# A change to a kernel

A Trainium2 kernel in raw Bass for eight cores. Each change is traced through the code before it is run; then its result is given, and at the end why.

## The inputs

From the reference program:

~~~python
D_MODEL = 2048
BATCH = 4
SEQ = 4096
DEPTH = 1
POOL_WIDTH = D_MODEL // 2
POOL_WINDOWS = (2, 4, 8, 16)
N_POOL_GROUPS = len(POOL_WINDOWS)
POOL_GROUP = POOL_WIDTH // N_POOL_GROUPS
CONV_WIDTH = D_MODEL // 2
CONV_KERNEL = 31
D_FF = ((8 * D_MODEL // 3 + 255) // 256) * 256
N_BRANCHES = 2
IN_WIDTH = POOL_WIDTH + 2 * CONV_WIDTH + N_BRANCHES * D_MODEL
FFN_RESIDUAL_WEIGHT = 0.5
EPS = 1e-6
kernel_name = "gated_pool_conformer_macaron_block"
def setup_inputs(seed: int = 0) -> dict:
    key = jax.random.key(seed)
    ks = jax.random.split(key, 24)
    f32 = jnp.float32
    def nrm(k, shape, fan_in, scale=1.0):
        return (jax.random.normal(k, shape, f32) * (scale * fan_in ** -0.5)).astype(f32)
    def gain(k, shape):
        return (1.0 + 0.02 * jax.random.normal(k, shape, f32)).astype(f32)
    L = DEPTH
    return {
        "x": jax.random.normal(ks[0], (BATCH, SEQ, D_MODEL), f32),
        "ffn1_norm": gain(ks[1], (L, D_MODEL)),
        "ffn1_w_in": nrm(ks[2], (L, D_MODEL, 2 * D_FF), D_MODEL),
        "ffn1_w_out": nrm(ks[3], (L, D_FF, D_MODEL), D_FF),
        "mix_norm": gain(ks[4], (L, D_MODEL)),
        "w_in": nrm(ks[5], (L, D_MODEL, IN_WIDTH), D_MODEL),
        "b_in": (0.02 * jax.random.normal(ks[6], (L, IN_WIDTH), f32)).astype(f32),
        "pool_w_grp": nrm(ks[7], (L, N_POOL_GROUPS, POOL_GROUP, POOL_GROUP), POOL_GROUP),
        "pool_scale": gain(ks[8], (L, POOL_WIDTH)),
        "pool_w_proj": nrm(ks[9], (L, POOL_WIDTH, D_MODEL), POOL_WIDTH),
        "conv_dw": nrm(ks[10], (L, CONV_KERNEL, CONV_WIDTH), CONV_KERNEL),
        "conv_b": (0.02 * jax.random.normal(ks[11], (L, CONV_WIDTH), f32)).astype(f32),
        "conv_ln_g": gain(ks[12], (L, CONV_WIDTH)),
        "conv_ln_b": (0.02 * jax.random.normal(ks[13], (L, CONV_WIDTH), f32)).astype(f32),
        "conv_w_proj": nrm(ks[14], (L, CONV_WIDTH, D_MODEL), CONV_WIDTH),
        "w_out": nrm(ks[15], (L, D_MODEL, D_MODEL), D_MODEL),
        "ffn2_norm": gain(ks[16], (L, D_MODEL)),
        "ffn2_w_in": nrm(ks[17], (L, D_MODEL, 2 * D_FF), D_MODEL),
        "ffn2_w_out": nrm(ks[18], (L, D_FF, D_MODEL), D_FF),
        "final_norm": gain(ks[19], (D_MODEL,)),
    }
~~~

## The kernel

This version passes the check below. Parts that the changes do not touch are left out, as marked.

~~~python
from contextlib import ExitStack
import numpy as np
import concourse.bass as bass
import concourse.mybir as mybir
from concourse.bass_utils import run_bass_kernel_spmd
F32 = mybir.dt.float32
BF16 = mybir.dt.bfloat16
AF = mybir.ActivationFunctionType
ALU = mybir.AluOpType
D = 2048
DFF = 5632
NKD = D // 128
NKF = DFF // 128
SEQ = 4096
BATCH = 4
TOK_CORE = 2048
T = 1024
HALO = 32
WCOL = T + HALO
NT = TOK_CORE // T
POOLW = 1024
CONVW = 1024
KCONV = 31
INW = POOLW + 2 * CONVW + 2 * D
EPS = 1e-6
RING = 4
NBANK = 8
PE, ACT, DVE, POOL, SP = "tensor", "scalar", "vector", "gpsimd", "sync"
ENGS = (PE, ACT, DVE, POOL, SP)
# ... lines 30 to 32 left out
C_NF = C_N3 + NKD
C_BIN = C_NF + NKD
C_PSC = C_BIN + INW // 128
C_CVB = C_PSC + 8
C_LNG = C_CVB + 8
C_LNB = C_LNG + 8
C_CVK = C_LNB + 8
C_MASK = C_CVK + 8 * KCONV
C_EPS = C_MASK + 1
C_INVC = C_EPS + 1
NCST = C_INVC + 4 * HALO
class Buf:
    __slots__ = ("name", "w", "r")
    def __init__(self, name):
        self.name = name
        self.w = None
        self.r = []
class Prog:
    def __init__(self, nc, stack, dry=False):
        self.nc = nc
        self.stack = stack
        self.dry = dry
        self.q = {e: [] for e in ENGS}
        self.sems = {}
        self.cnt = {}
        self.seen = {e: {} for e in ENGS}
        for e in ENGS:
            self.newsem(e)
        self.n_ops = 0
    def newsem(self, key):
        if not self.dry:
            self.sems[key] = self.stack.enter_context(self.nc.semaphore("s_" + str(key)))
        self.cnt[key] = 0
        return key
    def _deps(self, eng, reads, writes):
        need = {}
        def add(tok, raw):
            if tok is None:
                return
            key, val, teng = tok
            if teng == eng and key == eng and eng == PE:
                return
            if need.get(key, 0) < val:
                need[key] = val
# ... lines 77 to 83 left out
        for key, val in need.items():
# ... lines 85 to 87 left out
        return out
    def op(self, eng, fn, reads=(), writes=(), semkey=None, incval=1):
        if self.dry:
            return None
        waits = self._deps(eng, reads, writes)
        key = semkey if semkey is not None else eng
        self.cnt[key] += incval
        tok = (key, self.cnt[key], eng)
        sems = self.sems
        sem = sems[key]
        def emit(e, waits=waits, fn=fn, sem=sem, incval=incval):
            for k, v in waits:
                e.wait_ge(sems[k], v)
            fn(e).then_inc(sem, incval)
        self.q[eng].append(emit)
        self.n_ops += 1
        for b in writes:
            b.w = tok
            b.r = []
        for b in reads:
            b.r.append(tok)
        return tok
    def wait_for(self, eng, bufs):
        if self.dry:
            return
        waits = self._deps(eng, bufs, ())
        sems = self.sems
        def emit(e, waits=waits):
            for k, v in waits:
                e.wait_ge(sems[k], v)
        self.q[eng].append(emit)
    def emit_all(self):
        with self.nc.Block() as block:
            for ename in ENGS:
                lst = self.q[ename]
                if not lst:
                    continue
                def body(e, lst=lst):
                    for f in lst:
                        f(e)
                getattr(block, ename)(body)
THIRDS = [(0, 352), (352, 704), (704, 1056)]
HALVES = [(32, 544), (544, 1056)]
PG = 528
NPG = NKF
class WStream:
    def __init__(self, P, ring):
        self.P = P
        self.ring = ring
        self.n = 0
        self.bufs = [Buf(f"ring{i}") for i in range(RING)]
        self.semk = [P.newsem(f"ring{i}") for i in range(RING)]
        self.early = []
    def get(self, wt, k0, nk, c0, gate=()):
        if self.early:
            return self.early.pop(0)
        s = self.n % RING
        self.n += 1
        src = wt[k0 * 128:(k0 + nk) * 128, c0:c0 + 256].rearrange("(kc p) c -> p kc c", p=128)
        dst = self.ring[s]
        self.P.op(POOL, lambda e, dst=dst, src=src, nk=nk: e.dma_start(out=dst[:, 0:nk, :], in_=src),
                  reads=list(gate), writes=[self.bufs[s]], semkey=self.semk[s], incval=16)
        return s
def emit_program(nc, st, dr):
    P = Prog(nc, st)
    def sb(name, shape, dt):
        return st.enter_context(nc.sbuf_tensor(name, shape, dt))
    H = sb("H", [128, NKD, WCOL], BF16)
    BIG = sb("BIG", [128, NPG * PG], F32)
    SG = sb("SG", [128, 8 * PG], F32)
    CST = sb("CST", [128, NCST], F32)
    ONES = sb("ONES", [128, 128], F32)
    NTMP = 4
    TMP = [sb(f"TMP{i}", [128, WCOL], F32) for i in range(NTMP)]
    RS = sb("RS", [128, WCOL], F32)
    ACC = sb("ACC", [128, WCOL], F32)
    ACC2 = sb("ACC2", [128, WCOL], F32)
    GH = sb("GH", [128, 8, HALO], F32)
    UH = sb("UH", [128, 8, 16], F32)
    ring = [sb(f"ring{i}", [128, 16, 256], BF16) for i in range(RING)]
    banks = [st.enter_context(nc.psum_tensor(f"bank{i}", [128, 512], F32)) for i in range(NBANK)]
    W = WStream(P, ring)
    ACTB = BIG[:].bitcast(BF16).rearrange("p (c w) -> p c w", w=WCOL)
    GC = BIG[:, 0:20 * PG].rearrange("p (c w) -> p c w", w=WCOL)
    SGBF = SG[:].bitcast(BF16).rearrange("p (c w) -> p c w", w=WCOL)
    XS = SG[:].rearrange("p (c w) -> p c w", w=WCOL)
    XHV = H[:].rearrange("p c w -> p (c w)").bitcast(F32).rearrange("p (c w) -> p c w", w=WCOL)
    BIGX = BIG[:].rearrange("p (c w) -> p c w", w=WCOL)
# ... lines 176 to 179 left out
    b_CST, b_ONES = Buf("CST"), Buf("ONES")
    SEGB = [0, 352, 368, 512, 544, 704, 880, 1024, 1056]
    b_RSs = [Buf(f"RS{q}") for q in range(len(SEGB) - 1)]
    b_ACCs = [Buf(f"ACCs{q}") for q in range(len(SEGB) - 1)]
    b_ACC2, b_GH, b_UH = Buf("ACC2"), Buf("GH"), Buf("UH")
    b_ACC = b_ACCs
    b_bank = [Buf(f"bank{i}") for i in range(NBANK)]
    def seg(bufs, lo, hi):
        return [b for q, b in enumerate(bufs) if SEGB[q] < hi and SEGB[q + 1] > lo]
    def rsb(lo, hi):
        return seg(b_RSs, lo, hi)
    def gcb(s):
        return [pg[2 * s], pg[2 * s + 1]]
    def xsb(s):
        return [sgp[2 * s], sgp[2 * s + 1]]
    def merged(j):
        return ACTB[:, 20 + j, :]
    def pld(j):
        return ACTB[:, 36 + j, :]
    def sgb(j):
        return SGBF[:, j, :] if j < 8 else ACTB[:, 28 + j, :]
    def sgb_b(j):
        return [sgp[j]] if j < 8 else [pg[28 + j]]
    def uslot(s):
        return BIG[:, (20 + 4 * s) * PG:(24 + 4 * s) * PG].rearrange("p (c w) -> p c w", w=WCOL)
    def uslot_b(s):
        return pg[20 + 4 * s:24 + 4 * s]
    def ptile(s):
        return BIG[:, (28 + 4 * s) * PG:(32 + 4 * s) * PG].rearrange("p (c w) -> p c w", w=WCOL)
    def ptile_b(s):
        return pg[28 + 4 * s:32 + 4 * s]
    CNPG = [12, 13, 14, 15, 16, 17, 18, 19]
    CSLOT = [8, 9, 0, 1, 2, 3, 4, 5]
    state = {"bank": 0, "tmp": 0, "pe": 0.0, "tm": (0.0, 0.0)}
    held = set()
    def nbank():
        i = state["bank"]
        while i in held:
            i = (i + 1) % NBANK
        state["bank"] = (i + 1) % NBANK
        return i
    def ntmp():
        i = state["tmp"]
        state["tmp"] = (i + 1) % NTMP
        return i
    def cst(c):
        return CST[:, c:c + 1]
    def tl(pieces, i):
        if len(pieces) == 3:
            return pieces[i]
        return (i * 528, i * 528 + 512)
    def tlb(t, pieces, i):
        if len(pieces) == 3:
            return b_T[t][2 * i:2 * i + 2]
        return b_T[t][3 * i:3 * i + 3]
    P.op(SP, lambda e: e.dma_start(out=CST[:], in_=dr["cst"]), writes=[b_CST], semkey=P.newsem("cload"), incval=16)
    P.op(DVE, lambda e: e.memset(ONES[:], 1.0), writes=[b_ONES])
    xT, outT = dr["xT"], dr["outT"]
    dx = {k: [Buf(f"{k}_{j}") for j in range(NKD)] for k in ("x2", "x3", "x4")}
    b_out = [Buf(f"out{j}") for j in range(NKD)]
    sem_slot = {}
    def slot_sem(kind, s):
        if (kind, s) not in sem_slot:
            sem_slot[(kind, s)] = P.newsem(f"{kind}{s}")
        return sem_slot[(kind, s)]
    def load(dst, dst_b, src, src_b, key):
        P.op(SP, lambda e: e.dma_start(out=dst, in_=src), reads=src_b, writes=dst_b, semkey=key, incval=16)
    def rows(t, j):
        return t[j * 128:(j + 1) * 128, :]
    def mm_group(dsts, s, kb, nk, nkc, m, rhs, pieces):
        def mm(e):
            ins = None
            for kc in range(nk):
                k = kb + kc
                for (lo, hi), d in zip(pieces, dsts):
                    ins = e.matmul(banks[d][:, 0:hi - lo], ring[s][:, kc, m * 128:(m + 1) * 128], rhs(k)[:, lo:hi],
                                   start=(k == 0), stop=(k == nkc - 1))
            return ins
        return mm
    def proj(wt, nkc, c0, rhs, rb, pieces, stream=False, order=None, mid=None):
        dst = [[nbank() for _ in pieces] for m in range(2)]
        step = sum(max(hi - lo, 60) / 2400.0 + 0.0022 for lo, hi in pieces)
        for kb in range(0, nkc, 16):
            nk = min(16, nkc - kb)
            s = W.get(wt, kb, nk, c0)
            if stream:
                ks = order if order is not None else list(range(nk))
                for q, kc in enumerate(ks):
                    def mm(e, s=s, kc=kc, q=q):
                        ins = None
                        for m in range(2):
                            for (lo, hi), d in zip(pieces, dst[m]):
                                ins = e.matmul(banks[d][:, 0:hi - lo], ring[s][:, kc, m * 128:(m + 1) * 128],
                                               rhs(kc)[:, lo:hi], start=(q == 0), stop=(q == nkc - 1))
                        return ins
                    P.op(PE, mm, reads=[W.bufs[s]] + rb(kc), writes=[b_bank[d] for m in range(2) for d in dst[m]])
                    if mid is not None and q in mid:
                        mid[q](dst)
                state["pe"] += 2 * nk * step
                state["tm"] = (state["pe"], state["pe"])
            else:
                deps = [b for k in range(kb, kb + nk) for b in rb(k)]
                tm = []
                for m in range(2):
                    P.op(PE, mm_group(dst[m], s, kb, nk, nkc, m, rhs, pieces), reads=[W.bufs[s]] + deps,
                         writes=[b_bank[d] for d in dst[m]])
                    state["pe"] += nk * step
                    tm.append(state["pe"])
                state["tm"] = tuple(tm)
        return dst
    def rhs_H(k):
        return H[:, k, :]
    def hb(k):
        return [b_H[k]]
    class Finish:
        def __init__(self, acc, b_acc, n, dst, b_dst, lo0):
            self.acc, self.b_acc, self.n, self.dst, self.b_dst, self.lo0 = acc, b_acc, n, dst, b_dst, lo0
            self.at = []
        def mm(self, lo, hi, bnk, off):
            P.op(PE, lambda e: e.matmul(banks[bnk][:, off:off + hi - lo], ONES[:], self.acc[:, lo:hi],
                                        start=True, stop=True),
                 reads=self.b_acc + [b_ONES], writes=[b_bank[bnk]])
            self.at.append((lo, hi, bnk, off))
        def main(self):
            if self.lo0 == 0:
                pcs = [(0, 512), (512, 1024)]
            else:
                pcs = HALVES
            for lo, hi in pcs:
                self.mm(lo, hi, nbank(), 0)
        def rest(self, bnk):
            if self.lo0 == 0:
                self.mm(1024, 1056, bnk, 352)
        def root(self, p0, p1):
            cuts = [0, 352, 512, 704, 1024, 1056] if self.lo0 == 0 else [32, 288, 544, 800, 1056]
            for lo, hi in zip(cuts, cuts[1:]) if p0 == self.lo0 else ():
                a, z, bnk, off = next(q for q in self.at if q[0] <= lo and hi <= q[1])
                b_d = seg(self.b_dst, lo, hi)
                P.op(ACT, lambda e, lo=lo, hi=hi, bnk=bnk, o=off + lo - a: e.activation(
                    out=self.dst[:, lo:hi], in_=banks[bnk][:, o:o + hi - lo], func=AF.Sqrt, bias=cst(C_EPS),
                    scale=1.0 / self.n), reads=[b_bank[bnk], b_CST], writes=b_d + ([b_bank[bnk]] if off else []))
            for lo, hi in zip(cuts, cuts[1:]):
                if lo < p0 or hi > p1:
                    continue
                b_d = seg(self.b_dst, lo, hi)
                P.op(DVE, lambda e, lo=lo, hi=hi: e.reciprocal(out=self.dst[:, lo:hi], in_=self.dst[:, lo:hi]),
                     reads=b_d, writes=b_d)
    def stats_rs(acc, b_acc, lo):
        f = Finish(acc, b_acc, D, RS, b_RSs, lo)
        return {11: lambda dst: f.main(), 15: lambda dst: f.rest(dst[0][0])}, f.root
    class Stats:
        def __init__(self, acc, b_acc, lo, cg):
            self.acc, self.b_acc, self.lo, self.cg = acc, b_acc, lo, cg
            self.k = 0
            self.first = None
            self.pend = []
        def flush(self):
            lo = self.lo
            n = WCOL - lo
            for t in self.pend:
                if self.k == 0:
                    self.first = t
                else:
                    if self.k == 1:
                        in0, in0b = TMP[self.first][:, 0:n], b_T[self.first]
                    else:
                        in0, in0b = self.acc[:, lo:WCOL], self.b_acc
                    P.op(DVE, lambda e, t=t, in0=in0: e.tensor_tensor(out=self.acc[:, lo:WCOL], in0=in0,
                                                                     in1=TMP[t][:, 0:n], op=ALU.add),
                         reads=in0b + b_T[t], writes=self.b_acc)
                self.k += 1
            self.pend = []
        def feed(self, j, x, xb, h_dve=False):
            lo = self.lo
            n = WCOL - lo
            t = ntmp()
            P.op(ACT, lambda e: e.activation(out=TMP[t][:, 0:n], in_=x[:, lo:WCOL], func=AF.Square),
                 reads=xb, writes=b_T[t])
            if self.cg is not None:
                cg = self.cg + j
                if h_dve:
                    P.op(DVE, lambda e: e.tensor_scalar(out=H[:, j, lo:WCOL], in0=x[:, lo:WCOL], scalar1=cst(cg),
                                                        scalar2=None, op0=ALU.mult),
                         reads=xb + [b_CST], writes=[b_H[j]])
                else:
                    P.op(ACT, lambda e: e.activation(out=H[:, j, lo:WCOL], in_=x[:, lo:WCOL], func=AF.Copy,
                                                     scale=cst(cg)), reads=xb + [b_CST], writes=[b_H[j]])
            self.pend.append(t)
    def ffn_in(w_in, pieces, stats0, hooks):
        for b in range(NKF // 2):
            dg = proj(w_in, NKD, b * 256, rhs_H, hb, pieces, stream=(b == 0), mid=stats0[0] if b == 0 else None)
            ts = [ntmp(), ntmp()]
            if b == 0:
                work = [(m, i) for i in range(len(pieces)) for m in range(2)]
            else:
                work = [(m, i) for m in range(2) for i in range(len(pieces))]
            for m, i in work:
                lo, hi = pieces[i]
                if b == 0 and m == 0:
                    stats0[1](lo, hi)
                a, z = tl(pieces, i)
                t = ts[m]
                tb = tlb(t, pieces, i)
                P.op(DVE, lambda e, t=t, a=a, z=z, lo=lo, hi=hi, d=dg[m][i]: e.tensor_tensor(
                    out=TMP[t][:, a:z], in0=banks[d][:, 0:hi - lo], in1=RS[:, lo:hi], op=ALU.mult),
                    reads=[b_bank[dg[m][i]]] + rsb(lo, hi), writes=tb)
                P.op(ACT, lambda e, t=t, a=a, z=z: e.activation(out=TMP[t][:, a:z], in_=TMP[t][:, a:z], func=AF.Silu),
                     reads=tb, writes=tb)
            du = proj(w_in, NKD, DFF + b * 256, rhs_H, hb, pieces)
            for m in range(2):
                for i in range(len(pieces)):
                    lo, hi = pieces[i]
                    a, z = tl(pieces, i)
                    t = ts[m]
                    tb = tlb(t, pieces, i)
                    P.op(DVE, lambda e, t=t, a=a, z=z, lo=lo, hi=hi, d=du[m][i]: e.tensor_tensor(
                        out=TMP[t][:, a:z], in0=banks[d][:, 0:hi - lo], in1=TMP[t][:, a:z], op=ALU.mult),
                        reads=[b_bank[du[m][i]]] + tb, writes=tb)
                for i in range(len(pieces)):
                    lo, hi = pieces[i]
                    a, z = tl(pieces, i)
                    t = ts[m]
                    tb = tlb(t, pieces, i)
                    j = 2 * b + m
                    P.op(DVE, lambda e, t=t, a=a, z=z, lo=lo, hi=hi, j=j: e.tensor_tensor(
                        out=ACTB[:, j, lo:hi], in0=TMP[t][:, a:z], in1=RS[:, lo:hi], op=ALU.mult),
                        reads=tb + rsb(lo, hi), writes=[pg[j]])
            if b in hooks:
                hooks[b]()
    def out_stage(wt, nkc, rhs, rb, pieces, scale, home, x_load, x_store, stats, side=None, ahead=4, stream=False):
        lo = pieces[0][0]
        for cb in range(NKD // 2):
            dy = proj(wt, nkc, cb * 256, rhs, rb, pieces, stream=stream and cb == 0)
            stats.flush()
            for m in range(2):
                j = 2 * cb + m
                x, xb, _ = home(j)
                for i, (a, z) in enumerate(pieces):
                    P.op(DVE, lambda e, x=x, a=a, z=z, d=dy[m][i]: e.scalar_tensor_tensor(
                        out=x[:, a:z], in0=banks[d][:, 0:z - a], scalar=scale, in1=x[:, a:z],
                        op0=ALU.mult, op1=ALU.add), reads=[b_bank[dy[m][i]]] + xb, writes=xb)
                stats.feed(j, x, xb)
            for m in range(2):
                x_store(2 * cb + m)
            for m in range(2):
                if 2 * cb + m + ahead < NKD:
                    x_load(2 * cb + m + ahead)
            if side is not None:
                side(cb)
        stats.flush()
    def store_to(name, home, lo=HALO):
        def f(j):
            x, xb, key = home(j)
            P.op(SP, lambda e: e.dma_start(out=rows(dr[name], j)[:, lo:WCOL], in_=x[:, lo:WCOL]), reads=xb,
                 writes=[dx[name][j]], semkey=slot_sem("st_", key), incval=16)
        return f
    def load_from(name, home, lo=HALO):
        def f(j):
            x, xb, key = home(j)
            load(x[:, lo:WCOL], xb, rows(dr[name], j)[:, lo:WCOL], [dx[name][j]], slot_sem("ld_", key))
        return f
    def load_input(ti, home, late=()):
        def f(j):
            x, xb, key = home(j)
            if ti == 0:
                load(x[:, 0:WCOL], xb, xT[j * 128:(j + 1) * 128, 0:WCOL], list(late), slot_sem("ld_", key))
            else:
                c0 = HALO + ti * T
                load(x[:, HALO:WCOL], xb, xT[j * 128:(j + 1) * 128, c0:c0 + T], [], slot_sem("ld_", key))
        return f
    def home4(j):
        s = j % 4
        return XS[:, s, :], xsb(s), f"xs{s}"
    def home2(base):
        def f(j):
            s = base + j % 2
            return XS[:, s, :], xsb(s), f"xs{s}"
        return f
    def home_last(j):
        if 4 <= j < 12:
            c = j - 4
            return XHV[:, c, :], [b_H[2 * c], b_H[2 * c + 1]], f"xh{c}"
        if j < 4:
            x, xb = [(RS[:], b_RSs), (ACC2[:], [b_ACC2]), (TMP[2][:], b_T[2]), (TMP[3][:], b_T[3])][j]
            return x, xb, f"xl{j}"
        s = j % 4
        return XS[:, s, :], xsb(s), f"xs{s}"
    def home_big(j):
        return BIGX[:, j, :], [pg[2 * j], pg[2 * j + 1]], f"xb{j}"
    def home_x2(j):
        if j >= 12:
            return home4(j)
        return BIGX[:, 10 + j, :], [pg[20 + 2 * j], pg[21 + 2 * j]], f"xb{10 + j}"
    def mixer(ti, pieces, stats0):
        first = ti == 0
        lo0 = pieces[0][0]
        cv = {"n": 0, "ready": 0, "t": 0.0}
        state["pe"] = 0.0
        def conv_op():
# ... lines 479 to 485 left out
            if i == 0:
                P.op(DVE, lambda e: e.tensor_scalar(
                    out=c[:, HALO:WCOL], in0=g[:, 2:2 + T], scalar1=cst(C_CVK + j * KCONV), scalar2=cst(C_CVB + j),
                    op0=ALU.mult, op1=ALU.add), reads=gb + [b_CST], writes=cb_)
            else:
                P.op(DVE, lambda e: e.scalar_tensor_tensor(
                    out=c[:, HALO:WCOL], in0=g[:, 2 + i:2 + i + T], scalar=cst(C_CVK + j * KCONV + i),
                    in1=c[:, HALO:WCOL], op0=ALU.mult, op1=ALU.add), reads=gb + cb_ + [b_CST], writes=cb_)
        def until(t):
            while cv["n"] < 2 * KCONV * cv["ready"] and cv["t"] + 1.3 <= t + 0.6:
                conv_op()
                cv["t"] += 1.3
            cv["t"] = max(cv["t"], t)
        def dve(cost, t):
            until(t)
            cv["t"] += cost
        def sig(b_out, out, d, n, cbias):
            P.op(ACT, lambda e: e.activation(out=out, in_=banks[d][:, 0:n], func=AF.Sigmoid, bias=cst(cbias)),
                 reads=[b_bank[d], b_CST], writes=b_out)
        ld2 = load_from("x2", home_x2, lo0)
        for j in range(12):
            ld2(j)
        ORD = [12, 13, 14, 15] + list(range(12))
        for b in range(4):
            da = proj(dr["w_in"], NKD, POOLW + b * 256, rhs_H, hb, pieces, stream=(b in (0, 2)),
                      order=ORD if b == 2 else None, mid=stats0[0] if b == 0 else None)
            tm = state["tm"]
            if b == 0:
                cv["t"] = state["pe"] + 2.0
                work = [(m, i) for i in range(len(pieces)) for m in range(2)]
            else:
                work = [(m, i) for m in range(2) for i in range(len(pieces))]
            for m, i in work:
                j = 2 * b + m
                lo, hi = pieces[i]
                if b == 0 and m == 0:
                    stats0[1](lo, hi)
                if b < 2:
                    dve(0.66, tm[m])
                    P.op(DVE, lambda e, j=j, lo=lo, hi=hi, d=da[m][i]: e.tensor_tensor(
                        out=GC[:, j, lo:hi], in0=banks[d][:, 0:hi - lo], in1=RS[:, lo:hi], op=ALU.mult),
                        reads=[b_bank[da[m][i]]] + rsb(lo, hi), writes=gcb(j))
                else:
                    P.op(ACT, lambda e, j=j, lo=lo, hi=hi, d=da[m][i]: e.activation(
                        out=GC[:, j, lo:hi], in_=banks[d][:, 0:hi - lo], func=AF.Identity, bias=cst(C_BIN + 8 + j)),
                        reads=[b_bank[da[m][i]], b_CST], writes=gcb(j))
            dg = proj(dr["w_in"], NKD, POOLW + CONVW + b * 256, rhs_H, hb, pieces, stream=(b == 1),
                      order=ORD if b == 1 else None)
            tm = state["tm"]
            def normalise(ks):
                for k in ks:
                    x, xb, _ = home_x2(k)
                    dve(1.28, tm[0] - 13.0)
                    P.op(DVE, lambda e, x=x, k=k: e.scalar_tensor_tensor(
                        out=H[:, k, lo0:WCOL], in0=x[:, lo0:WCOL], scalar=cst(C_N2 + k), in1=RS[:, lo0:WCOL],
                        op0=ALU.mult, op1=ALU.mult), reads=xb + rsb(lo0, WCOL) + [b_CST], writes=[b_H[k]])
            if b == 1:
                normalise(ORD[:10])
            ts = [ntmp(), ntmp()]
            for m in range(2):
                j = 2 * b + m
                for i, (lo, hi) in enumerate(pieces):
                    a, z = tl(pieces, i)
                    tb = tlb(ts[m], pieces, i)
                    if b < 2:
                        dve(0.65, tm[m])
                        P.op(DVE, lambda e, t=ts[m], a=a, z=z, lo=lo, hi=hi, d=dg[m][i]: e.tensor_tensor(
                            out=TMP[t][:, a:z], in0=banks[d][:, 0:hi - lo], in1=RS[:, lo:hi], op=ALU.mult),
                            reads=[b_bank[dg[m][i]]] + rsb(lo, hi), writes=tb)
                        P.op(ACT, lambda e, t=ts[m], a=a, z=z, j=j: e.activation(
                            out=TMP[t][:, a:z], in_=TMP[t][:, a:z], func=AF.Sigmoid, bias=cst(C_BIN + 16 + j)),
                            reads=tb + [b_CST], writes=tb)
                    else:
                        sig(tb, TMP[ts[m]][:, a:z], dg[m][i], hi - lo, C_BIN + 16 + j)
# ... lines 560 to 583 left out
        def pool_windows(gi, t0):
# ... lines 585 to 601 left out
            PL = ACTB[:, 36 + j0:38 + j0, :]
# ... lines 603 to 618 left out
        def pool_mix(gi):
            j0 = 2 * gi
            wt = dr["pool_w_grp"]
            dm = proj(wt[gi * 256:(gi + 1) * 256, :], 2, 0, lambda k: pld(j0 + k), lambda k: [pg[36 + j0 + k]], HALVES)
            for m in range(2):
                for i, (lo, hi) in enumerate(HALVES):
                    P.op(ACT, lambda e, m=m, lo=lo, hi=hi, d=dm[m][i]: e.activation(
                        out=pld(j0 + m)[:, lo:hi], in_=banks[d][:, 0:hi - lo], func=AF.Copy, scale=cst(C_PSC + j0 + m)),
                        reads=[b_bank[dm[m][i]], b_CST], writes=[pg[36 + j0 + m]])
# ... lines 628 to 650 left out
        def gate_a(cb):
            dga = proj(dr["w_in"], NKD, POOLW + 2 * CONVW + cb * 256, rhs_H, hb, HALVES)
            ts = [ntmp(), ntmp()]
            for m in range(2):
                j = 2 * cb + m
                for i, (lo, hi) in enumerate(HALVES):
                    a, z = tl(HALVES, i)
                    sig(tlb(ts[m], HALVES, i), TMP[ts[m]][:, a:z], dga[m][i], hi - lo, C_BIN + 24 + j)
            return ts
# ... lines 660 to 676 left out
        def cc(j):
            return GC[:, CSLOT[j], :]
        def ccb(j):
            return gcb(CSLOT[j])
        def mean_mm(js):
            for i, (lo, hi) in enumerate(HALVES):
                for j in js:
                    P.op(PE, lambda e, j=j, lo=lo, hi=hi, d=bk[i]: e.matmul(banks[d][:], ONES[:], cc(j)[:, lo:hi],
                                                                           start=(j == 0), stop=(j == 7)),
                         reads=ccb(j) + [b_ONES], writes=[b_bank[bk[i]]])
        def gate_b(cb, m, dgb):
            j = 2 * cb + m
            for i, (lo, hi) in enumerate(HALVES):
                sig(sgb_b(j), sgb(j)[:, lo:hi], dgb[m][i], hi - lo, C_BIN + 40 + j)
# ... lines 691 to 706 left out
        def gb7(m):
            P.op(PE, mm_group(dgb[m], s_gb, 0, NKD, NKD, m, rhs_H, HALVES),
                 reads=[W.bufs[s_gb]] + b_H, writes=[b_bank[d] for d in dgb[m]])
        def centre(i):
            lo, hi = HALVES[i]
            for j in range(8):
                P.op(DVE, lambda e, j=j: e.scalar_tensor_tensor(
                    out=cc(j)[:, lo:hi], in0=banks[bk[i]][:], scalar=-1.0 / CONVW, in1=cc(j)[:, lo:hi],
                    op0=ALU.mult, op1=ALU.add), reads=[b_bank[bk[i]]] + ccb(j), writes=[b_ch[j][i]])
        tsq = []
        def square(i, j):
            lo, hi = HALVES[i]
            if j % 2 == 0:
                tsq.append(ntmp())
            t = tsq[-1]
            a, z = tl(HALVES, j % 2)
            tb = tlb(t, HALVES, j % 2)
            P.op(ACT, lambda e: e.activation(out=TMP[t][:, a:z], in_=cc(j)[:, lo:hi], func=AF.Square),
                 reads=[b_ch[j][i]], writes=tb)
            return t, a, z, tb
        def sumsq(i, at):
            for j in range(8):
                t, a, z, tb = at[j]
                P.op(PE, lambda e, t=t, a=a, z=z, j=j: e.matmul(banks[sq[i]][:], ONES[:], TMP[t][:, a:z],
                                                               start=(j == 0), stop=(j == 7)),
                     reads=tb + [b_ONES], writes=[b_bank[sq[i]]])
        def root_act(i):
            lo, hi = HALVES[i]
            for lo in (lo, lo + 256):
                P.op(ACT, lambda e, lo=lo, o=lo - HALVES[i][0]: e.activation(
                    out=ACC[:, lo:lo + 256], in_=banks[sq[i]][:, o:o + 256], func=AF.Sqrt, bias=cst(C_EPS),
                    scale=1.0 / CONVW), reads=[b_bank[sq[i]], b_CST], writes=seg(b_ACCs, lo, lo + 256))
        def scale(i):
            lo, hi = HALVES[i]
            for q in (lo, lo + 256):
                b_d = seg(b_ACCs, q, q + 256)
                P.op(DVE, lambda e, q=q: e.reciprocal(out=ACC[:, q:q + 256], in_=ACC[:, q:q + 256]), reads=b_d, writes=b_d)
            for j in range(8):
                P.op(DVE, lambda e, j=j: e.tensor_tensor(out=cc(j)[:, lo:hi], in0=cc(j)[:, lo:hi], in1=ACC[:, lo:hi],
                                                         op=ALU.mult),
                     reads=[b_ch[j][i]] + seg(b_ACCs, lo, hi), writes=[b_ch[j][i]])
        CNV = [ACTB[:, 12 + j, :] for j in range(4)]
        CNV += [ACC2[:].bitcast(BF16)[:, q * WCOL:(q + 1) * WCOL] for q in range(2)]
        CNV += [RS[:].bitcast(BF16)[:, q * WCOL:(q + 1) * WCOL] for q in range(2)]
        b_own = [[pg[12 + j]] for j in range(4)] + [[b_ACC2]] * 2 + [b_RSs] * 2
        b_cn = [[Buf(f"cn{j}_{i}") for i in range(2)] for j in range(8)]
        def silu(i):
            lo, hi = HALVES[i]
            for j in range(8):
                P.op(ACT, lambda e, j=j: e.activation(out=CNV[j][:, lo:hi], in_=cc(j)[:, lo:hi], func=AF.Silu,
                                                      bias=cst(C_LNB + j), scale=cst(C_LNG + j)),
                     reads=[b_ch[j][i], b_CST] + ccb(j), writes=[b_cn[j][i]] + (b_own[j] if i == 0 and j in (0, 1, 2, 3, 4, 6) else []))
        gb7(0)
        centre(0)
# ... lines 761 to 766 left out
        root_act(0)
        scale(0)
        gate_b(7, 1, dgb)
        sumsq(1, at1)
        silu(0)
        root_act(1)
        scale(1)
        silu(1)
        held.clear()
        def bb_mm(s, cb, i, m):
            lo, hi = HALVES[i]
            d = nbank()
            def mm(e):
                ins = None
                for k in range(8):
                    ins = e.matmul(banks[d][:], ring[s][:, k, m * 128:(m + 1) * 128], CNV[k][:, lo:hi],
                                   start=(k == 0), stop=(k == 7))
                return ins
            P.op(PE, mm, reads=[W.bufs[s]] + [b_cn[k][i] for k in range(8)] + cn_all, writes=[b_bank[d]])
            return d
        def bb_out(cb, i, m, d):
            lo, hi = HALVES[i]
            j = 2 * cb + m
            t = ntmp()
            a, z = tl(HALVES, i)
            tb = tlb(t, HALVES, i)
            P.op(DVE, lambda e: e.tensor_tensor(out=TMP[t][:, a:z], in0=banks[d][:], in1=sgb(j)[:, lo:hi], op=ALU.mult),
                 reads=[b_bank[d]] + sgb_b(j), writes=tb)
            P.op(DVE, lambda e: e.tensor_tensor(out=merged(j)[:, lo:hi], in0=TMP[t][:, a:z], in1=merged(j)[:, lo:hi],
                                                op=ALU.add), reads=tb + [pg[20 + j]], writes=[pg[20 + j]])
        cn_all = [b for q in (0, 1, 2, 3) for b in [pg[12 + q]]] + [b_ACC2] + b_RSs
        for c0 in (0, 4):
            ss = [W.get(dr["conv_w_proj"], 0, 8, (c0 + q) * 256) for q in range(4)]
            order = [(q, i, m) for i in range(2) for q in range(4) for m in range(2)] if c0 == 0 else \
                [(q, i, m) for q in range(4) for m in range(2) for i in range(2)]
            for q, i, m in order:
                bb_out(c0 + q, i, m, bb_mm(ss[q], c0 + q, i, m))
        ld = load_from("x2", home4)
        for j in range(4):
            ld(j)
        sx = Stats(ACC, b_ACC, HALO, C_N3)
        out_stage(dr["w_out"], NKD, merged, lambda k: [pg[20 + k]], HALVES, 1.0, home4, ld, store_to("x3", home4), sx,
                  stream=True)
    def acts(k):
        return ACTB[:, k, :]
    def acts_b(k):
        return [pg[k]]
    def last_out(wt, ti):
        PA, PB = (HALO, 704), (704, WCOL)
        b_x = [[Buf(f"fx{j}_{p}") for p in range(2)] for j in range(NKD)]
        part = [PA, PB]
        cutsA = [(HALO, 368), (368, 704)]
        cnt = {"t": 0, "n": 0, 0: 0, 1: 0}
        pend = []
        def otmp():
            t = cnt["t"]
            cnt["t"] = 1 - t
            return t
        def add_up():
            for t, lo, hi, ps in pend:
                tb = b_T[t]
                if cnt["n"] == 0:
                    P.op(DVE, lambda e, t=t, lo=lo, hi=hi: e.tensor_copy(out=ACC[:, lo:hi], in_=TMP[t][:, lo:hi]),
                         reads=tb, writes=seg(b_ACCs, lo, hi))
                else:
                    P.op(DVE, lambda e, t=t, lo=lo, hi=hi: e.tensor_tensor(
                        out=ACC[:, lo:hi], in0=ACC[:, lo:hi], in1=TMP[t][:, lo:hi], op=ALU.add),
                        reads=tb + seg(b_ACCs, lo, hi), writes=seg(b_ACCs, lo, hi))
                cnt["n"] += 1
            pend.clear()
        def evict(j, ps, lo, hi, d):
            x, xb, _ = home_last(j)
            P.op(DVE, lambda e: e.scalar_tensor_tensor(
                out=x[:, lo:hi], in0=banks[d][:, 0:hi - lo], scalar=0.5, in1=x[:, lo:hi], op0=ALU.mult, op1=ALU.add),
                reads=[b_bank[d]] + xb, writes=[b_x[j][p] for p in ps])
        def square(j, ps, lo, hi):
            x = home_last(j)[0]
            t = otmp()
            P.op(ACT, lambda e: e.activation(out=TMP[t][:, lo:hi], in_=x[:, lo:hi], func=AF.Square),
                 reads=[b_x[j][p] for p in ps], writes=b_T[t])
            pend.append((t, lo, hi, ps))
# ... lines 848 to 855 left out
        add_up()
        def products(slots, pieces, mid=None):
            dst = [[nbank() for _ in pieces] for m in range(2)]
            for q, (s, kb, nk) in enumerate(slots):
                deps = [b for k in range(kb, kb + nk) for b in acts_b(k)]
                for m in range(2):
                    P.op(PE, mm_group(dst[m], s, kb, nk, NKF, m, acts, pieces), reads=[W.bufs[s]] + deps,
                         writes=[b_bank[d] for d in dst[m]])
                if mid is not None and q == 0:
                    mid()
            return dst
        def fetch(cb):
            return [(W.get(wt, kb, min(16, NKF - kb), cb * 256), kb, min(16, NKF - kb)) for kb in range(0, NKF, 16)]
        def settle(cb, p, dst, pieces):
            for m in range(2):
                j = 2 * cb + m
                for i, (a, z) in enumerate(pieces):
                    evict(j, (p,), a, z, dst[m][i])
                square(j, (p,), *part[p])
                add_up()
        def sums(pieces):
            at = []
            for lo, hi in pieces:
                d = nbank()
                P.op(PE, lambda e, lo=lo, hi=hi, d=d: e.matmul(banks[d][:, 0:hi - lo], ONES[:], ACC[:, lo:hi],
                                                               start=True, stop=True),
                     reads=seg(b_ACCs, lo, hi) + [b_ONES], writes=[b_bank[d]])
                at.append(d)
            return at
        def finish(p, pieces, at):
            for (lo, hi), d in zip(pieces, at):
                P.op(ACT, lambda e, lo=lo, hi=hi, d=d: e.activation(
                    out=ACC[:, lo:hi], in_=banks[d][:, 0:hi - lo], func=AF.Sqrt, bias=cst(C_EPS), scale=1.0 / D),
                    reads=[b_bank[d], b_CST], writes=seg(b_ACCs, lo, hi))
            for lo, hi in pieces:
                P.op(DVE, lambda e, lo=lo, hi=hi: e.reciprocal(out=ACC[:, lo:hi], in_=ACC[:, lo:hi]),
                     reads=seg(b_ACCs, lo, hi), writes=seg(b_ACCs, lo, hi))
            lo, hi = part[p]
            for j in range(NKD):
                x = home_last(j)[0]
                P.op(DVE, lambda e, x=x, j=j: e.scalar_tensor_tensor(
                    out=x[:, lo:hi], in0=x[:, lo:hi], scalar=cst(C_NF + j), in1=ACC[:, lo:hi],
                    op0=ALU.mult, op1=ALU.mult), reads=[b_x[j][p]] + seg(b_ACCs, lo, hi) + [b_CST], writes=[b_x[j][p]])
                ob = Buf(f"outl{j}_{p}")
                b_last.append(ob)
                P.op(SP, lambda e, x=x, j=j: e.dma_start(
                    out=outT[j * 128:(j + 1) * 128, ti * T + lo - HALO:ti * T + hi - HALO], in_=x[:, lo:hi]),
                    reads=[b_x[j][p]], writes=[ob], semkey=P.newsem(f"sl{j}_{p}"), incval=16)
        b_last = []
        pa = [(HALO, 368), (368, 704)]
        s6 = fetch(6)
        settle(6, 0, products(s6, pa), pa)
        s7 = fetch(7)
        d7 = products(s7, pa)
        settle(7, 0, d7, pa)
        box = []
        d7b = products(s7, [PB], mid=lambda: box.extend(sums(pa)))
        finish(0, pa, box)
        settle(7, 1, d7b, [PB])
        s6 = fetch(6)
        d6b = products(s6, [PB])
        settle(6, 1, d6b, [PB])
        pb = [(704, 880), (880, WCOL)]
        finish(1, pb, sums(pb))
        P.wait_for(SP, b_last + b_out)
    early = [W.get(dr["ffn1_w_in"], 0, NKD, 0)]
    for j in range(NKD):
        load_input(0, home_big, [] if j < 2 else [W.bufs[0]])(j)
    early += [W.get(dr["ffn1_w_in"], 0, NKD, c0, home_big(NKD - 1)[1]) for c0 in (DFF, 256, DFF + 256)]
    W.early = early
    s0 = Stats(ACC2, [b_ACC2], 0, C_N1)
    for j in range(NKD):
        s0.feed(j, *home_big(j)[:2], h_dve=(j % 2 == 0))
        if j % 2 == 1:
            s0.flush()
    s0.flush()
    fin = None
    for ti in range(NT):
        last = ti == NT - 1
        pieces = THIRDS if ti == 0 else HALVES
        lo = pieces[0][0]
        hooks = {}
        if fin is not None:
            hooks[0] = fin[0]
            for q in range(NKD):
                hooks[1 + q] = (lambda q=q, fin=fin: fin[1](q))
        li = load_input(ti, home4, [pg[NKF - 12]])
        def pre(li=li):
            for j in range(4):
                li(j)
        hooks[NKF // 2 - 2] = pre
        ffn_in(dr["ffn1_w_in"], pieces, stats_rs(ACC2, [b_ACC2], lo), hooks)
        sx = Stats(ACC, b_ACC, lo, C_N2)
        out_stage(dr["ffn1_w_out"], NKF, acts, acts_b, pieces, 0.5, home4, li, store_to("x2", home4, lo), sx)
        mixer(ti, pieces, stats_rs(ACC, b_ACC, lo))
        hooks = {}
        st_in = stats_rs(ACC, b_ACC, HALO)
        if not last:
            hx = home2(0)
            l3 = load_from("x3", hx)
            hn = home2(2)
            ln = load_input(ti + 1, hn)
            def pre(l3=l3, ln=ln):
                for j in range(2):
                    l3(j)
                for j in range(2):
                    ln(j)
            hooks[NKF // 2 - 2] = pre
            ffn_in(dr["ffn2_w_in"], HALVES, st_in, hooks)
            sf = Stats(ACC, b_ACC, HALO, None)
            sn = Stats(ACC2, [b_ACC2], HALO, C_N1)
            def side(cb, sn=sn, ln=ln, hn=hn):
                sn.flush()
                for m in range(2):
                    sn.feed(2 * cb + m, *hn(2 * cb + m)[:2])
                for m in range(2):
                    if 2 * cb + m + 2 < NKD:
                        ln(2 * cb + m + 2)
                if cb == 7:
                    sn.flush()
            out_stage(dr["ffn2_w_out"], NKF, acts, acts_b, HALVES, 0.5, hx, l3, store_to("x4", hx), sf, side=side, ahead=2)
            l4 = load_from("x4", home4)
            def fin_a(l4=l4):
                f = Finish(ACC, b_ACC, D, ACC, b_ACC, HALO)
                f.main()
                f.root(HALO, WCOL)
                for j in range(4):
                    l4(j)
            def fin_b(j, ti=ti, l4=l4):
                x, xb, key = home4(j)
                P.op(DVE, lambda e: e.scalar_tensor_tensor(
                    out=x[:, HALO:WCOL], in0=x[:, HALO:WCOL], scalar=cst(C_NF + j), in1=ACC[:, HALO:WCOL],
                    op0=ALU.mult, op1=ALU.mult), reads=xb + b_ACC + [b_CST], writes=xb)
                P.op(SP, lambda e: e.dma_start(out=outT[j * 128:(j + 1) * 128, ti * T:(ti + 1) * T], in_=x[:, HALO:WCOL]),
                     reads=xb, writes=[b_out[j]], semkey=slot_sem("so_", key), incval=16)
                if j + 4 < NKD:
                    l4(j + 4)
            fin = (fin_a, fin_b)
        else:
            l3 = load_from("x3", home_last)
            def pre(l3=l3):
                for j in range(12, NKD):
                    l3(j)
            hooks[NKF // 2 - 2] = pre
            ffn_in(dr["ffn2_w_in"], HALVES, st_in, hooks)
            for j in range(12):
                l3(j)
            last_out(dr["ffn2_w_out"], ti)
    P.emit_all()
    return P
def build_nc():
    nc = bass.Bass("TRN2", target_bir_lowering=False)
    ntok = NT * T
    dr = {}
    def din(name, shape):
        dr[name] = nc.dram_tensor(name, list(shape), F32, kind="ExternalInput").ap()
    din("xT", (D, HALO + ntok))
    din("cst", (128, NCST))
    din("ffn1_w_in", (D, 2 * DFF))
    din("ffn1_w_out", (DFF, D))
    din("w_in", (D, INW))
    din("pool_w_grp", (POOLW, 256))
    din("pool_w_proj", (POOLW, D))
    din("conv_w_proj", (CONVW, D))
    din("w_out", (D, D))
    din("ffn2_w_in", (D, 2 * DFF))
    din("ffn2_w_out", (DFF, D))
    dr["outT"] = nc.dram_tensor("outT", [D, ntok], F32, kind="ExternalOutput").ap()
    for k in ("x2", "x3", "x4"):
        dr[k] = nc.dram_tensor(k, [D, WCOL], F32, kind="Internal").ap()
# ... lines 1026 to 1030 left out
    def put(col, vec):
        n = vec.shape[0] // 128
        c[:, col:col + n] = vec.reshape(n, 128).T
# ... lines 1034 to 1082 left out
_NC_CACHE = {}
def kernel(**inputs):
    if "nc" not in _NC_CACHE:
        _NC_CACHE["nc"] = build_nc()
    nc = _NC_CACHE["nc"]
    maps = make_in_maps(inputs, 8)
    res = run_bass_kernel_spmd(nc, maps, core_ids=list(range(8)))
    out = np.empty((BATCH, SEQ, D), np.float32)
    for c in range(8):
        b, hf = divmod(c, 2)
        out[b, hf * TOK_CORE:(hf + 1) * TOK_CORE, :] = res.results[c]["outT"].T
    return out
~~~

## The check

Each version is built for the chip and then run in the instruction-level simulator with its race detector on. The run must end, and the outputs must be finite and agree with the reference within bounds. A version can fail by a data race, a semaphore race, a deadlock, NaN or inf, wrong values, a read of memory that it has not written, or a refusal by the build. The simulator fills memory that was never written with NaN and refuses most reads of bytes that still belong to an earlier tile.

## Change 1, to the kernel above

~~~diff
--- before.py
+++ after.py
@@ -242,8 +242,8 @@
         if (kind, s) not in sem_slot:
             sem_slot[(kind, s)] = P.newsem(f"{kind}{s}")
         return sem_slot[(kind, s)]
-    def load(dst, dst_b, src, src_b, key):
-        P.op(SP, lambda e: e.dma_start(out=dst, in_=src), reads=src_b, writes=dst_b, semkey=key, incval=16)
+    def load(dst, dst_b, src, src_b, key, eng=SP):
+        P.op(eng, lambda e: e.dma_start(out=dst, in_=src), reads=src_b, writes=dst_b, semkey=key, incval=16)
     def rows(t, j):
         return t[j * 128:(j + 1) * 128, :]
     def mm_group(dsts, s, kb, nk, nkc, m, rhs, pieces):
@@ -295,6 +295,7 @@
         def __init__(self, acc, b_acc, n, dst, b_dst, lo0):
             self.acc, self.b_acc, self.n, self.dst, self.b_dst, self.lo0 = acc, b_acc, n, dst, b_dst, lo0
             self.at = []
+            self.cuts = [0, 352, 512, 704, 1024, 1056] if lo0 == 0 else [32, 288, 544, 800, 1056]
         def mm(self, lo, hi, bnk, off):
             P.op(PE, lambda e: e.matmul(banks[bnk][:, off:off + hi - lo], ONES[:], self.acc[:, lo:hi],
                                         start=True, stop=True),
@@ -307,26 +308,23 @@
                 pcs = HALVES
             for lo, hi in pcs:
                 self.mm(lo, hi, nbank(), 0)
-        def rest(self, bnk):
+        def rest(self):
             if self.lo0 == 0:
-                self.mm(1024, 1056, bnk, 352)
-        def root(self, p0, p1):
-            cuts = [0, 352, 512, 704, 1024, 1056] if self.lo0 == 0 else [32, 288, 544, 800, 1056]
-            for lo, hi in zip(cuts, cuts[1:]) if p0 == self.lo0 else ():
+                self.mm(1024, 1056, self.at[0][2], 0)
+        def roots(self, tail):
+            for lo, hi in zip(self.cuts, self.cuts[1:]):
+                if (lo >= 1024) != tail:
+                    continue
                 a, z, bnk, off = next(q for q in self.at if q[0] <= lo and hi <= q[1])
                 b_d = seg(self.b_dst, lo, hi)
                 P.op(ACT, lambda e, lo=lo, hi=hi, bnk=bnk, o=off + lo - a: e.activation(
                     out=self.dst[:, lo:hi], in_=banks[bnk][:, o:o + hi - lo], func=AF.Sqrt, bias=cst(C_EPS),
-                    scale=1.0 / self.n), reads=[b_bank[bnk], b_CST], writes=b_d + ([b_bank[bnk]] if off else []))
-            for lo, hi in zip(cuts, cuts[1:]):
-                if lo < p0 or hi > p1:
-                    continue
-                b_d = seg(self.b_dst, lo, hi)
+                    scale=1.0 / self.n), reads=[b_bank[bnk], b_CST], writes=b_d)
                 P.op(DVE, lambda e, lo=lo, hi=hi: e.reciprocal(out=self.dst[:, lo:hi], in_=self.dst[:, lo:hi]),
                      reads=b_d, writes=b_d)
-    def stats_rs(acc, b_acc, lo):
+    def stats_rs(acc, b_acc, lo, q=6):
         f = Finish(acc, b_acc, D, RS, b_RSs, lo)
-        return {11: lambda dst: f.main(), 15: lambda dst: f.rest(dst[0][0])}, f.root
+        return {q: lambda dst: (f.main(), f.roots(False)), q + 3: lambda dst: (f.rest(), f.roots(True))}, None
     class Stats:
         def __init__(self, acc, b_acc, lo, cg):
             self.acc, self.b_acc, self.lo, self.cg = acc, b_acc, lo, cg
@@ -375,8 +373,6 @@
                 work = [(m, i) for m in range(2) for i in range(len(pieces))]
             for m, i in work:
                 lo, hi = pieces[i]
-                if b == 0 and m == 0:
-                    stats0[1](lo, hi)
                 a, z = tl(pieces, i)
                 t = ts[m]
                 tb = tlb(t, pieces, i)
@@ -438,11 +434,11 @@
             x, xb, key = home(j)
             load(x[:, lo:WCOL], xb, rows(dr[name], j)[:, lo:WCOL], [dx[name][j]], slot_sem("ld_", key))
         return f
-    def load_input(ti, home, late=()):
+    def load_input(ti, home, late=(), eng=SP):
         def f(j):
             x, xb, key = home(j)
             if ti == 0:
-                load(x[:, 0:WCOL], xb, xT[j * 128:(j + 1) * 128, 0:WCOL], list(late), slot_sem("ld_", key))
+                load(x[:, 0:WCOL], xb, xT[j * 128:(j + 1) * 128, 0:WCOL], list(late), slot_sem("lp_" if eng == POOL else "ld_", key), eng)
             else:
                 c0 = HALO + ti * T
                 load(x[:, HALO:WCOL], xb, xT[j * 128:(j + 1) * 128, c0:c0 + T], [], slot_sem("ld_", key))
@@ -518,8 +514,6 @@
             for m, i in work:
                 j = 2 * b + m
                 lo, hi = pieces[i]
-                if b == 0 and m == 0:
-                    stats0[1](lo, hi)
                 if b < 2:
                     dve(0.66, tm[m])
                     P.op(DVE, lambda e, j=j, lo=lo, hi=hi, d=da[m][i]: e.tensor_tensor(
@@ -799,8 +793,23 @@
             ss = [W.get(dr["conv_w_proj"], 0, 8, (c0 + q) * 256) for q in range(4)]
             order = [(q, i, m) for i in range(2) for q in range(4) for m in range(2)] if c0 == 0 else \
                 [(q, i, m) for q in range(4) for m in range(2) for i in range(2)]
+            for g in ((0, 1), (2, 3)) if c0 == 0 else ():
+                lo, hi = HALVES[0]
+                qm = [(q, m) for q in g for m in range(2)]
+                ds = [nbank() for _ in qm]
+                for k in range(8):
+                    def mm(e, k=k):
+                        ins = None
+                        for (q, m), d in zip(qm, ds):
+                            ins = e.matmul(banks[d][:], ring[ss[q]][:, k, m * 128:(m + 1) * 128], CNV[k][:, lo:hi],
+                                           start=(k == 0), stop=(k == 7))
+                        return ins
+                    P.op(PE, mm, reads=[W.bufs[ss[q]] for q in g] + [b_cn[k][0]] + b_own[k], writes=[b_bank[d] for d in ds])
+                for (q, m), d in zip(qm, ds):
+                    bb_out(q, 0, m, d)
             for q, i, m in order:
-                bb_out(c0 + q, i, m, bb_mm(ss[q], c0 + q, i, m))
+                if c0 > 0 or i > 0:
+                    bb_out(c0 + q, i, m, bb_mm(ss[q], c0 + q, i, m))
         ld = load_from("x2", home4)
         for j in range(4):
             ld(j)
@@ -918,11 +927,10 @@
         pb = [(704, 880), (880, WCOL)]
         finish(1, pb, sums(pb))
         P.wait_for(SP, b_last + b_out)
-    early = [W.get(dr["ffn1_w_in"], 0, NKD, 0)]
+    W.early = [W.get(dr["ffn1_w_in"], 0, NKD, 0)]
+    ld0 = load_input(0, home_big, eng=POOL)
     for j in range(NKD):
-        load_input(0, home_big, [] if j < 2 else [W.bufs[0]])(j)
-    early += [W.get(dr["ffn1_w_in"], 0, NKD, c0, home_big(NKD - 1)[1]) for c0 in (DFF, 256, DFF + 256)]
-    W.early = early
+        ld0(j)
     s0 = Stats(ACC2, [b_ACC2], 0, C_N1)
     for j in range(NKD):
         s0.feed(j, *home_big(j)[:2], h_dve=(j % 2 == 0))
@@ -944,7 +952,7 @@
             for j in range(4):
                 li(j)
         hooks[NKF // 2 - 2] = pre
-        ffn_in(dr["ffn1_w_in"], pieces, stats_rs(ACC2, [b_ACC2], lo), hooks)
+        ffn_in(dr["ffn1_w_in"], pieces, stats_rs(ACC2, [b_ACC2], lo, 11 if ti == 0 else 6), hooks)
         sx = Stats(ACC, b_ACC, lo, C_N2)
         out_stage(dr["ffn1_w_out"], NKF, acts, acts_b, pieces, 0.5, home4, li, store_to("x2", home4, lo), sx)
         mixer(ti, pieces, stats_rs(ACC, b_ACC, lo))
@@ -978,7 +986,7 @@
             def fin_a(l4=l4):
                 f = Finish(ACC, b_ACC, D, ACC, b_ACC, HALO)
                 f.main()
-                f.root(HALO, WCOL)
+                f.roots(False)
                 for j in range(4):
                     l4(j)
             def fin_b(j, ti=ti, l4=l4):
~~~

### Trace

1. The diff in order.
- `load` takes `eng`, and issues from the queue of that engine.
- `Finish` stores `self.cuts`. `rest()` now writes columns 0:32 of the first stats bank instead of columns 352:384 of a projection bank. `root` becomes `roots(tail)`, with Sqrt and reciprocal interleaved per cut.
- `stats_rs` hooks at q and q+3 (6 and 9 by default, 11 and 14 for the first ffn1). The `stats0[1](lo, hi)` calls go away in `ffn_in` and `mixer`.
- `load_input` takes `eng`, with semaphores `lp_xb0` to `lp_xb15` for POOL.
- `mixer`: for `c0 == 0`, half 0, two groups g=(0,1) and (2,3) with four banks each, and one PE op per k. The remaining loop skips half 0.
- Start: one early ring fetch, then 16 x loads on POOL.
- `fin_a` calls `roots(False)`.

2. x loads on POOL. `home_big(j)` writes BIG columns of chunk j, F32 to F32, which is legal from GpSimd. Each has its own semaphore, one DMA each, with a value of 16. The later SP loads through `home_x2` use `ld_xb10` to `ld_xb21`, which are different keys. Do two DMAs in flight share a semaphore? No, by the `"lp_" if eng == POOL` key. Semaphores visible: 5 engines, 4 ring, 1 cload, 16 lp, 12 ld_xb, 12 for xs (ld, st, so), 12 for xh and xl, 32 for sl: 94, far below 256.

3. Early ring. Slot 0 is fetched, so `W.n` is 1. The first `get` of `ffn_in` pops slot 0. The next call, c0=DFF, fetches into slot 1, and then 256 into slot 2. Slots and data agree. Closed by `return self.early.pop(0)`.

4. `Finish` for lo0=0. In a stream over THIRDS, `dst` takes six banks and `main` the other two, since `nbank` rotates over 8. `at` = (0,512,b,0), (512,1024,b',0). `roots(False)` handles cuts 0, 352, 512 and 704, each inside one entry. At q+3, `rest` writes bank b columns 0:32 with start=True. Could it overwrite sums that ACT still reads? The Sqrt ops put reads on `b_bank[b]`, and the PE op names it as a write, so it waits. `roots(True)` finds (1024,1056,b,0) with offset 0. Correct.

5. For lo0=32 the cuts start at 32, 288, 544 and 800, all below 1024, so `roots(False)` covers all of them. The tail call matches nothing and `rest` emits nothing. In `fin_a`, dst and acc are both ACC. Both matmuls precede the Sqrt writes and are registered as reads of `b_ACCs`. Closed.

6. Every consumer of RS in block 0 is emitted after the stream ends, and hooks 6/9 or 11/14 are below 16. So the removed root calls are covered, and each consumer still names `rsb(lo, hi)`. Each wait targets an op emitted earlier, so these hunks form no cycle.

7. The new groups. The PE function is
`def mm(e, k=k):` with body `zip(qm, ds)`, `ring[ss[q]]`, `CNV[k][:, lo:hi]`.
Only `k` is bound as a default. When does the body run? `op` stores `emit`, which calls `fn(e)` only inside `P.emit_all()`, after `mixer` has returned. The names `qm`, `ds`, `ss`, `lo` and `hi` are locals of the `mixer` call and are read then with their last values.

8. Last values. `lo, hi` is HALVES[0], the intended value. `ss` is rebound for c0=4, but four successive gets on a ring of 4 give the same four slots in the same order, so this is harmless. `qm` and `ds` are assigned for g=(0,1) and then for g=(2,3); the c0=4 trip runs no g loop. At emission all 16 functions hold qm = [(2,0),(2,1),(3,0),(3,1)] and the second set of four banks. Does an existing closure differ? `proj` uses a free `dst`, but that is local to one call of `proj` and never rebound there; `bb_mm` has a local `d` per call. Here the loop rebinds inside a single call.

9. Group one, k=0, as emitted: declared reads are `W.bufs[ss[0]]`, `W.bufs[ss[1]]`, `b_cn[0][0]` and `pg[12]`; the declared writes are banks ds1. The actual accesses are reads of `ring[ss[2]]` and `ring[ss[3]]`, and writes of banks ds2. The waits were computed from the declared list in `_deps`.

10. Is the ring read ordered some other way? The DMAs that fill `ring[ss[2]]` and `ring[ss[3]]` with `conv_w_proj` were issued just before on POOL, each with its own ring semaphore. PE's waits on those two keys for the new values come first with group two, which lists q=2,3. Waits on ACT for silu say nothing of these DMAs. The Trainium skill's DMA page says only the full completion increment shows that the data has landed. So the PE read of slots ss[2] and ss[3] is unordered with the DMA writes: a data race in the first mixer.

11. PSUM side. Group one writes banks ds2 without naming them in its declared writes. The two sets cover all 8 banks, so `sq[1]` is in one of them. `root_act(1)` reads `banks[sq[1]]` on ACT after silu(0), while group one at k=0 waits only for the first silu(0) output. If `sq[1]` falls in ds2, the matmul can collide with that read. The bank numbers depend on lines left out, so this one is only possible.

12. Values. The banks ds1 are never written by group one, yet `bb_out(q, 0, m, d)` for q=0,1 multiplies their old contents by the gates and adds that to `merged(0..3)`. Group two starts again with k=0 and gives its own correct sums. So output chunks 0 to 3, half 0, are finite but wrong on every schedule, and `w_out` spreads them over all features.

13. Otherwise the groups are sound: each bank gets start at k=0 and stop at k=7, `b_own[k]` names CNV storage, and the rest of the loop runs half 1 for c0=0.

14. Weighing. Late binding of `qm` and `ds` is certain. It yields an unordered access on the ring slots in the first mixer, before any output is compared, and wrong values at the end. With the race detector on, the race should be met first; if the weights happen to land early and the detector judges by time alone, wrong values remain. The forecast is a data race.

Verdict before the run: it fails with a data race (chance of passing: 2 in 100).

### Result

The version failed with a data race.

~~~text
RaceCondition: Single-core race (core 0)
READ(ring2) without proper synchronization with prior op WRITE(ring2) that updates s_ring2 to 448, but this READ only waited on s_ring2 >= 432. The prior op is SDMA packets on SWDGE queue 0 (qPoolDynamic) engines 0,1,2,3,4,5,6,7,8,9,10,11,12,13,14,15 (#126 on engine 0).
Prior Instruction I-34183 :  PL DMACopy out=[dt.bfloat16@ring2_set:[[4096, 128], [256, 8], [1, 256]]] in=[dt.float32@conv_w_proj_set+512:[[2048, 128], [262144, 8], [1, 256]]] queue=qPoolDynamic mode=Copy oob_is_err=True cce_op=AluOpType.bypass single_packet=False ant_dge_precooked=False  update:S[s_ring2]+=16
Current Instruction I-9235 :  PE Matmult out=[dt.float32@bank6_set:[[512, 128], [1, 512]]] in=[dt.bfloat16@BIG_set+12704:[[46464, 128], [1, 512]], dt.bfloat16@ring2_set:[[4096, 128], [1, 128]]] start_tensor_calc=True stop_tensor_calc=False tile_size=(128, 128) tile_position=(0, 0) 
~~~

## Trying a fix

Steps 7 to 10 found it. The message's source `conv_w_proj_set+512` is q=2, read at ring2 into `bank6` with `BIG_set+12704`, that is `CNV[0]`, half 0. Group one, k=0, waits for 432; the fetch brings 448. `qm` and `ds` must be bound per group; `ss` is bound alike.

~~~diff
--- before.py
+++ after.py
@@ -799,5 +799,5 @@
                 ds = [nbank() for _ in qm]
                 for k in range(8):
-                    def mm(e, k=k):
+                    def mm(e, k=k, qm=qm, ds=ds, ss=ss):
                         ins = None
                         for (q, m), d in zip(qm, ds):
~~~

With defaults, each of the 16 functions keeps its own four (q, m) pairs, its banks and the slots of this trip, so accesses match the declared `W.bufs` and `b_bank`. `lo` and `hi` keep HALVES[0], since the printed rest of `mixer` rebinds neither. No semaphore or space is added. The remaining risk is a second fault behind the race, in the earlier `roots` hooks or the POOL loads; steps 4 to 6 hold against the printed lines. Chance of passing: 88 in 100.

The patched version passed the check.

The run confirms that binding the loop's names in `mm` ends the race, and that no fault the check sees was hidden behind it; the patched version was not run on a chip. The patch cures the fault, adds no wait and gives up no part of the change. `ss=ss` was not tested apart and alters no slot: the four later fetches return the same four slots. The hooks and the POOL loads passed only together with the rest. One sentence of the try is loose: group one, k=0, does not itself wait for 432, because its declared list names no buffer of ring2; the 432 is the highest count that PE had waited for on `s_ring2` before it, in earlier work.

## Why change 1 failed

The rule comes from the code: waits are built from the declared lists when `P.op` is called, while the body runs in `emit_all`, so both must see the same values. Before the change each call of `bb_mm` had its own `s`, `lo`, `hi` and `d`, which no later trip could rebind. A chip would be harmed too: weights could be stale, as the Trainium skill's DMA page (full semaphore increment means landed) implies, and on any schedule `bb_out` would use banks that group one did not write (not run).

The trace in hindsight. The forecast was right. Steps 7 to 10 decided it, and the message names one of the two slots of step 10. Step 11 has a false detail: it says group one at k=0 "waits only for the first silu(0) output", yet its declared set, as step 9 lists, also holds two ring buffers, `pg[12]` and the four banks of the first `ds`. Its bank conflict rested on left-out bank numbers and stays open; the patched version declares the banks it writes, so it lacks that fault and the wrong sums of step 12. Step 14 guessed at a detector that judges by time; the message compares semaphore counts. The sum of 94 semaphores recounts correctly for printed keys.

To carry over. When a deferred instruction function is added inside a loop, check that every name in its body that the loop rebinds still gives, when the body runs, the value that the declared lists were built with. A default argument or a local of one helper call ensures this; a free name is safe only where its last value is the same, as with `lo`, `hi` and the slots in `ss` here.
